# A change to a kernel

A Trainium2 kernel in Tile. Each change is traced through the code before it is run; then its result is given, and at the end why.

## The inputs

From the reference program:

~~~python
D_MODEL = 1024
BATCH = 1
SEQ = 1024
DEPTH = 1
GRID_W = 64
CTX_LEN = 256
D_MIX = D_MODEL
D_SSM = D_MIX // 2
SSM_HEADDIM = 64
SSM_HEADS = D_SSM // SSM_HEADDIM
SSM_STATE = 128
SSM_GROUPS = 2
SSM_CONV = 5
SSD_CHUNK = 128
XBC_DIM = D_SSM + 2 * SSM_GROUPS * SSM_STATE
D_CONV = D_MIX - D_SSM
CONV_WIDTH = 31
IN_COLS = D_SSM + XBC_DIM + 2 * SSM_HEADS + 2 * D_CONV
PEER_HEADS = 8
PEER_KEY_DIM = 256
N_KEYS = 128
N_EXPERTS = N_KEYS * N_KEYS
PEER_TOPK = 16
PEER_BLOCK = 128
EPS = 1e-6
kernel_name = "hymba_ssd_conformer_peer_dit_layer"
_first_inputs = setup_inputs
~~~

The reference program's inputs, by name, type and shape:

~~~text
x: float32 [1, 1024, 1024]
c: float32 [1, 1024]
ctx: float32 [1, 256, 1024]
c_ctx: float32 [1024]
ada_w: float32 [1, 1024, 6144]
ada_b: float32 [1, 6144]
norm1_w: float32 [1, 1024]
norm2_w: float32 [1, 1024]
w_in: float32 [1, 1024, 2576]
ssm_conv_w: float32 [1, 5, 1024]
ssm_conv_b: float32 [1, 1024]
ssm_dt_bias: float32 [1, 2, 8]
ssm_a_log: float32 [1, 2, 8]
ssm_d: float32 [1, 8]
ssm_norm_w: float32 [1, 512]
cfm_conv_w: float32 [1, 31, 512]
cfm_conv_b: float32 [1, 512]
cfm_ln_w: float32 [1, 512]
cfm_ln_b: float32 [1, 512]
w_out: float32 [1, 1024, 1024]
peer_wq: float32 [1, 1024, 2048]
peer_subkeys: float32 [1, 8, 2, 128, 128]
peer_u: float32 [1, 16384, 1024]
peer_v: float32 [1, 16384, 1024]
final_norm_w: float32 [1024]
~~~

## The kernel

This version passes the check below. Parts that the changes do not touch are left out, as marked.

~~~python
import math
from contextlib import ExitStack
import concourse.bass as bass
import concourse.tile as tile
from concourse import mybir
from concourse._compat import with_exitstack
F32 = mybir.dt.float32
F32R = mybir.dt.float32r
BF16 = mybir.dt.bfloat16
I32 = mybir.dt.int32
U32 = mybir.dt.uint32
AF = mybir.ActivationFunctionType
OP = mybir.AluOpType
PSUM = bass.MemoryType.PSUM
DRAM = bass.MemoryType.DRAM
P = 128
D = 1024
KD = D // P
T = 1024
NT = T // P
TC = 256
NTC = TC // P
TA = T + TC
NZ = NT + NTC
GW = 64
ROWS = T // GW
NH = 8
HD = 64
K5 = 5
K31 = 31
NEXP = 16384
TOPK = 16
EPS = 1e-6
NEG = -3.0e38
ND = 5
TD = ND * P
TH = TD // 2
NS = 7
NGB = 5
IN_US, OUT_US = 18, 11
GE = 8
SUMS = [(0, 1, 0, 16), (1, 2, 0, 8), (2, 3, 0, 5), (3, 4, 0, 4), (4, 5, 0, 3), (5, 8, 0, 2), (8, 16, 0, 1)]
UPPER = [(0, 1, 0, 8), (1, 2, 0, 4), (2, 4, 0, 2), (4, 8, 0, 1)]
LOWER = [(0, 1, 8, 16), (1, 2, 4, 8), (2, 3, 2, 5), (3, 4, 2, 4), (4, 5, 1, 3), (5, 8, 1, 2), (8, 16, 0, 1)]
NCAND, NUP = 50, 20
def pairs(pieces):
    return [(i, j) for i0, i1, j0, j1 in pieces for i in range(i0, i1) for j in range(j0, j1)]
def hi_lo(nc, hi, lo, src, eng=None):
    nc.scalar.activation(hi, src, AF.Copy)
    (eng or nc.vector).tensor_tensor(lo, src, hi.bitcast(F32), op=OP.subtract)
def mm3(nc, out, a, b, n, start=True, stop=True):
    for t, (i, j) in enumerate(((1, 0), (0, 1), (0, 0))):
        for k in range(n):
            nc.tensor.matmul(out, a(k)[i], b(k)[j], start=start and t == 0 and k == 0,
                             stop=stop and t == 2 and k == n - 1)
@with_exitstack
def layer_kernel(ctx, tc, A, dbg=None):
    nc = tc.nc
    dbg = dbg or (lambda name, ap: None)
    ctx.enter_context(tc.manual_schedule())
    glob = ctx.enter_context(tc.tile_pool(name="glob", bufs=1))
    small = ctx.enter_context(tc.tile_pool(name="small", bufs=2))
    dram = ctx.enter_context(tc.tile_pool(name="dram", bufs=1, space=DRAM))
    ident = glob.tile([P, P], F32, name="ident")
    nc.sync.dma_start(ident, A["consts"][:, 0])
    ones = glob.tile([P, P], F32, name="ones")
    nc.vector.memset(ones, 1.0)
    iot = glob.tile([P, P], F32, name="iot")
    nc.sync.dma_start(iot, A["iota"][:P].partition_broadcast(P))
    epsc = glob.tile([P, 1], F32, name="epsc")
    nc.vector.memset(epsc, EPS)
    def rsqrt(dst, src, scale, n):
        v, s, q = (small.tile([P, NZ], F32, name=f"rs{i}")[:, :n] for i in range(3))
        nc.vector.tensor_scalar(v, src, scale, EPS, op0=OP.mult, op1=OP.add)
        nc.scalar.activation(s, v, AF.Sqrt)
        nc.vector.reciprocal(s, s)
        nc.vector.tensor_tensor(q, s, s, op=OP.mult)
        nc.vector.tensor_tensor(q, q, v, op=OP.mult)
        nc.vector.tensor_scalar(q, q, -0.5, 1.5, op0=OP.mult, op1=OP.add)
        nc.vector.tensor_tensor(dst, q, s, op=OP.mult)
    s2c = glob.tile([P, KD], F32, name="s2c")
    b2c = glob.tile([P, KD], F32, name="b2c")
    n2c = glob.tile([P, KD], F32, name="n2c")
    adab = glob.tile([P, 48], F32, name="adab")
    sc = glob.tile([P, KD, 2], F32, name="sc")
    m_dram = dram.tile([D, 2048], F32, name="m_dram")
    row_dram = dram.tile([1, D], F32, name="row_dram")
    x1_dram = dram.tile([T, D], F32, name="x1_dram")
    h2n_dram = dram.tile([T - TD, D], F32, name="h2n_dram")
    sc_dram = dram.tile([NT - NS, 4, P, 512], F32, name="sc_dram")
    g_dram = dram.tile([ND, 2, P, P, P // 2], F32, name="g_dram")
# ... lines 92 to 94 left out
    nc.sync.dma_start(tri, A["consts"][:, 1:])
# ... lines 96 to 104 left out
    gater = mixp.tile([P, D], F32, name="gater")
# ... lines 106 to 110 left out
    lpr = bc_st.enter_context(tc.tile_pool(name="lpr", bufs=2))
    psL = bc_st.enter_context(tc.tile_pool(name="psL", bufs=1, space=PSUM))
    ada = A["ada_w"].rearrange("(k p) n -> p k n", p=P)
# ... lines 114 to 121 left out
    def load(n):
        if n < len(order):
            WT[n] = wp.tile([P, KD, P], F32, name="w", bufs=1)
            nc.sync.dma_start(WT[n], A["w_in_t"][order[n]])
    def split(n):
        if n < len(order):
            w = WT[n]
            WT[n] = wp.tile([P, KD, P], F32R, name="wh"), wp.tile([P, KD, P], F32R, name="wl")
            hi_lo(nc, *WT[n], w, nc.gpsimd)
# ... lines 131 to 139 left out
    with ExitStack() as st:
# ... lines 141 to 143 left out
        nc.sync.dma_start(cc, A["cc"])
        nc.sync.dma_start(adab, A["ada_b_c"])
        n1c = lp1.tile([P, KD], F32, name="n1c")
        nc.sync.dma_start(n1c, A["norm1_w_c"])
        nc.sync.dma_start(n2c, A["norm2_w_c"])
# ... lines 149 to 152 left out
        for j in range(8):
            raw.append(rawp.tile([P, KD, 256], F32, name=f"raw{j}"))
            if j == 4:
                for k in range(KD):
                    nc.sync.dma_start(xk[k], A["xT"][k * P:(k + 1) * P, :])
                nc.sync.dma_start(xc, A["ctxT"].rearrange("(k p) t -> p k t", p=P))
# ... lines 159 to 179 left out
        def columns(j2, pm):
            rw = lpr.tile([P, KD, P], F32, name="ld")[:2].rearrange("p k n -> p (k n)")
            pT = psB.tile([P, KD, 2], F32, name="pm")
            for j in range(2):
                sl = slice(j * 512, j * 512 + 512)
                nc.scalar.activation(rw[:, sl], pm[:, sl], AF.Copy)
            for k in range(KD):
                nc.tensor.transpose(pT[:, k], rw[:, k * P:(k + 1) * P], ident[:2, :2])
            o = slice(8 - j2 * 8, 16 - j2 * 8)
            nc.vector.tensor_tensor(modc[:, o], pT, adab[:, o, None].to_broadcast([P, KD, 2]), op=OP.add)
        pm = psA.tile([2, D], F32, name="pa")
# ... lines 191 to 198 left out
        load(0)
# ... lines 200 to 203 left out
        rsqrt(r1, ps, 1.0 / D, NZ)
        split(0)
        load(1)
        pm = psA.tile([2, D], F32, name="pa")
# ... lines 208 to 222 left out
    queue, later, spare, call = [], [], [0.0], [0]
    def beside(us):
        spare[0] += us
        call[0] += 1
        for run in (queue, later):
            for g in list(run):
                while spare[0] > 0:
                    t = next(g, None)
# ... lines 231 to 235 left out
                    spare[0] -= t
        spare[0] = min(spare[0], 0.0)
    ready, asked = {}, [0]
    def ask():
        while asked[0] < 24 and len(ready) < 2:
# ... lines 241 to 244 left out
    def modulation():
        nc.sync.dma_start(gater, A["ada_b"][2048:3072].partition_broadcast(P))
# ... lines 247 to 258 left out
        for j in range(24):
            while j not in ready:
                yield -1
            while last and last[0][0] < call[0]:
# ... lines 263 to 275 left out
        while last:
# ... lines 277 to 282 left out
    def key_products():
        def load(g):
            sk = s2p.tile([P, P], F32, name="sk")
            nc.sync.dma_start(h2T[:, g % KD], A["wqT"][g * P:(g + 1) * P, :])
            nc.sync.dma_start(sk, A["skT"][g])
            return h2T[:, g % KD], sk
        nxt = load(0)
        yield
        for g in range(16):
            wq, sk = nxt
            if g + 1 < 16:
                nxt = load(g + 1)
# ... lines 295 to 305 left out
        for k in (4, 5, 6, 7, 0, 1, 2, 3):
            nc.sync.dma_start(h2T[:, k], A["w_out"][k * P:(k + 1) * P, :])
    with ExitStack() as st:
        cp = st.enter_context(tc.tile_pool(name="cp", bufs=3))
# ... lines 310 to 312 left out
        nc.sync.dma_start(cw5, A["ssm_conv_w_c"])
        nc.sync.dma_start(an, A["a_log"].partition_broadcast(P))
        nc.sync.dma_start(dcol, A["ssm_d_c"])
        cb5 = c1.tile([P, 8], F32, name="cb5")
        nc.sync.dma_start(cb5, A["ssm_conv_b_c"])
        cw31 = c1.tile([P, 4, K31], F32, name="cw31")
        nc.sync.dma_start(cw31, A["cfm_conv_w_c"])
        cvec = c1.tile([P, 3, 4], F32, name="cvec")
        nc.sync.dma_start(cvec, A["cfm_vec_c"])
        dtb = c1.tile([P, 16], F32, name="dtb")
        nc.sync.dma_start(dtb, A["dt_bias"].partition_broadcast(P))
        cb31, lnw, lnb = (cvec[:, i] for i in range(3))
        def project(n, ctx_too):
            wh, wl = WT.pop(n)
            out = psA.tile([P, T], F32, name="pa")
            for half in range(2):
                sl = slice(half * 512, half * 512 + 512)
# ... lines 330 to 336 left out
        def conv31(i, uf):
            u, acc = uf.rearrange("p (r c) -> p r c", c=GW), cfm[:, i].rearrange("p (r c) -> p r c", c=GW)
            half = K31 // 2
            n = GW if i < 2 else ROWS
            for o in range(-half, half + 1):
# ... lines 342 to 344 left out
                wgt = cw31[:, i, half + o:half + o + 1]
                if i < 2:
                    nc.vector.scalar_tensor_tensor(acc[:, :, dst], u[:, :, src], wgt, acc[:, :, dst], op0=OP.mult, op1=OP.add)
                else:
                    nc.vector.scalar_tensor_tensor(acc[:, dst], u[:, src], wgt, acc[:, dst], op0=OP.mult, op1=OP.add)
# ... lines 350 to 355 left out
        def layer_norm():
            yield -1
            pmn = psA.tile([P, T], F32, name="pa")
            for i in range(4):
                for half in range(2):
                    sl = slice(half * 512, half * 512 + 512)
# ... lines 362 to 364 left out
            for i in range(4):
# ... lines 366 to 369 left out
                for half in range(2):
                    sl = slice(half * 512, half * 512 + 512)
                    nc.tensor.matmul(pvr[:, sl], ones, sq[:, sl], start=i == 0, stop=i == 3)
            yield -1
            rs = cp.tile([P, T], F32, name="t")
            nc.scalar.activation(rs, pvr, AF.Sqrt, bias=epsc, scale=1.0 / 512)
            nc.vector.reciprocal(rs, rs)
            yield 1.13
            for i in range(4):
                nc.vector.tensor_tensor(cfm[:, i], cfm[:, i], rs, op=OP.mult)
# ... lines 380 to 423 left out
        held = {}
        later.append(modulation())
        for n, c in enumerate(order):
            split(n + 1)
            load(n + 2)
# ... lines 429 to 449 left out
            elif c == 20:
# ... lines 451 to 457 left out
                next(queue[-1])
# ... lines 459 to 487 left out
    nc.sync.dma_start(lex, A["iota"][P:].partition_broadcast(P))
    gates = tops.tile([P, NT - ND, P], F32, name="gates")
    idx = tops.tile([P, NT - ND, P], I32, name="idx")
    sel = ExitStack()
    h2p = sel.enter_context(tc.tile_pool(name="h2p", bufs=1, side="right"))
    h2T = h2p.tile([P, KD, T], F32, name="h2T")
    y = xsT[:, :, :T]
    keys = key_products()
    def step_keys(n):
        for _ in range(n):
            next(keys, None)
    def cols(z):
        return slice(z * P, z * P + P) if z < NT else slice(T + 4 + (z - NT) * P, T + 4 + (z - NT) * P + P)
    with ExitStack() as st:
# ... lines 502 to 558 left out
        def spread(z):
            pf = s2p.tile([P, NH, P], F32, name="pf")
            pb = s2p.tile([P, NH, P], F32, name="pb", bufs=1)
            for d, (buf, half) in enumerate(((pf, upper), (pb, lower))):
                nc.gpsimd.tensor_tensor(buf, half[:, None].to_broadcast([P, NH, P]),
# ... lines 564 to 572 left out
        for n, (z, d) in enumerate(pre):
            nxt, far = None, iter(())
            if n + 1 < len(pre):
                zn = pre[n + 1][0]
                if zn in todo:
                    todo.remove(zn)
                    far = reach(zn, 1)
                    next(far)
# ... lines 581 to 590 left out
            next(far, None)
# ... lines 592 to 628 left out
        far = reach(0, 0)
        next(far)
        decays(0)
        next(far, None)
# ... lines 633 to 635 left out
        for z in range(NT):
            more = z + 1 < NT
            if more:
                far = reach(z + 1, 0)
                next(far)
# ... lines 641 to 647 left out
            if more:
                next(far, None)
# ... lines 650 to 665 left out
    def natural(blocks, ps, tp, name):
        for z, k4 in [(z, k4) for z in blocks for k4 in range(2)]:
            pt = ps.tile([P, 4, P], F32, name="pt")
            for a in range(4):
                nc.tensor.transpose(pt[:, a], h2T[:, k4 * 4 + a, z * P:(z + 1) * P], ident)
            hn = tp.tile([P, 4, P], F32, name=name)
            nc.scalar.activation(hn, pt, AF.Copy)
            nc.sync.dma_start(h2n_dram[(z - ND) * P:(z - ND + 1) * P, k4 * 512:k4 * 512 + 512],
                              hn.rearrange("p k t -> p (k t)"))
            yield
    with ExitStack() as st:
# ... lines 677 to 683 left out
        nc.sync.dma_start(nw, A["ssm_norm_w_c"])
        woh = op1.tile([P, KD, D], F32R, name="woh")
        wol = op1.tile([P, KD, D], F32R, name="wol")
# ... lines 687 to 704 left out
        def second(z):
            xr = op2.tile([P, D], F32, name="xr", bufs=3)
            nc.sync.dma_start(xr, A["x"][z * P:z * P + P, :])
# ... lines 708 to 721 left out
        def multiply(z, half, x1):
            xr, cath, catl = B[z]
            cs = slice(half * 512, half * 512 + 512)
            p = psO.tile([P, 512], F32, name="po")
            for k0 in (4, 0):
                mm3(nc, p, lambda k: (cath[:, k0 + k], catl[:, k0 + k]), lambda k: (woh[:, k0 + k, cs], wol[:, k0 + k, cs]), 4,
                    start=k0 == 4, stop=k0 == 0)
            return p
        def residual(z, half, x1, p):
            cs = slice(half * 512, half * 512 + 512)
            nc.vector.tensor_tensor(x1[:, cs], p, gater[:, cs], op=OP.mult)
            nc.vector.tensor_tensor(x1[:, cs], x1[:, cs], B[z][0][:, cs], op=OP.add)
        def norm2(z, x1):
            xr = B[z][0]
            nc.sync.dma_start(x1_dram[z * P:(z + 1) * P], x1)
            ss = op2.tile([P, 1], F32, name="ss")
            nc.scalar.activation(xr, x1, AF.Square, accum_out=ss)
            rsqrt(r2[:, z:z + 1], ss, 1.0 / D, 1)
            nc.scalar.activation(xr, x1, AF.Copy, scale=r2[:, z:z + 1])
        def modulate2(z):
            xr = B.pop(z)[0]
            sl = slice(z * P, z * P + P)
            for k4 in range(2):
# ... lines 745 to 748 left out
                for a in range(4):
                    k = k4 * 4 + a
                    if k4:
                        nc.vector.tensor_scalar(h2T[:, k, sl], pt[:, a], s2c[:, k:k + 1], b2c[:, k:k + 1], op0=OP.mult, op1=OP.add)
                    else:
                        nc.scalar.activation(h2T[:, k, sl], pt[:, a], AF.Identity, bias=b2c[:, k:k + 1], scale=s2c[:, k:k + 1])
        G = {}
        def gate_load(j):
            G[j] = op2.tile([P, KD, P], F32, name="gw", bufs=1)
            G["row"] = op2.tile([P, P], F32, name="grow")
            nc.sync.dma_start(G["row"][:1], A["ada_b"][None, 5120 + j * P:5248 + j * P])
# ... lines 760 to 765 left out
        def gate_row(j):
# ... lines 767 to 775 left out
            nc.sync.dma_start(row_dram[:, j * P:j * P + P], g)
# ... lines 777 to 781 left out
        for k in (4, 5, 6, 7, 0, 1, 2, 3):
            hi_lo(nc, woh[:, k], wol[:, k], h2T[:, k], nc.gpsimd if k % 2 else None)
# ... lines 784 to 787 left out
        for z in range(NT):
            x1 = op2.tile([P, D], F32, name="x1")
# ... lines 790 to 797 left out
            if z + 1 == NT:
                for _ in natural([ND], psT, op2, "sq"):
                    pass
            p = multiply(z, 1, x1)
            gate_row((z - 1) % NT)
            if z + 1 < NT:
                gate_load(z)
            if z + 2 < NT:
                squares(z + 2)
            if z + 1 < NT:
                first(z + 1)
            if z == NT - 1:
                out_st.close()
                mp = scr_st.enter_context(tc.tile_pool(name="mp", bufs=1, side="right"))
                m = mp.tile([P, KD, 2048], F32, name="m")
                for hh in range(4):
                    cs = slice(hh * 512, hh * 512 + 512)
                    nc.sync.dma_start(m[:, :, cs], m_dram.rearrange("(k p) n -> p k n", p=P)[:, :, cs])
                residual(z, 1, x1, p)
            if z:
                modulate2(z - 1)
            if z < NT - 1:
                residual(z, 1, x1, p)
            norm2(z, x1)
            if z + 1 < NT:
                gate_sum(z)
        for _ in natural([ND + 1], psT, op2, "sq"):
            pass
        ps_st.close()
        psQ = scr_st.enter_context(tc.tile_pool(name="psQ", bufs=3, space=PSUM, side="right"))
        SC = {}
        def score(z, hh):
            ps = psQ.tile([P, 512], F32, name="pq")
            for k in range(KD):
                nc.tensor.matmul(ps, h2T[:, k, z * P:(z + 1) * P], m[:, k, hh * 512:hh * 512 + 512],
                                 start=k == 0, stop=k == KD - 1)
                if k % 2 and k < KD - 1:
                    yield
            yield
            SC[z, hh] = spl.tile([P, 4, P], F32, name="s")
            nc.scalar.activation(SC[z, hh].rearrange("p a b -> p (a b)"), ps, AF.Copy)
            if z >= NS:
                nc.sync.dma_start(sc_dram[z - NS, hh], SC.pop((z, hh)).rearrange("p a b -> p (a b)"))
        begun = [score(0, hh) for hh in range(0)]
        for g in begun:
            for _ in range(4):
                next(g)
        modulate2(NT - 1)
    mix.close()
    dbg("h2T", h2T)
    late = ExitStack()
# ... lines 849 to 860 stand in the diff
        for t, (x, y) in enumerate(((uh, hl2), (ul, hh2), (uh, hh2))):
            for half in range(2):
                for k in range(KD):
                    nc.tensor.matmul(pa[half], x[:, k], y[:, k, half * TH:half * TH + TH],
                                     start=t == 0 and k == 0, stop=t == 2 and k == KD - 1)
        return pa
    def prepare():
        U[0], U[1] = load_u(0), load_u(1)
        for _ in range(2):
            yield
        uh, ul = split_u(U.pop(0))
        pa = done[0] = [psA.tile([P, TH], F32, name="pa") for _ in range(2)]
        for k in range(KD):
            hi_lo(nc, hh2[:, k], hl2[:, k], h2T[:, k, :TD], nc.gpsimd if k % 2 else None)
            yield
            for half in range(2):
                for t, (x, y) in enumerate(((uh, hl2), (ul, hh2), (uh, hh2))):
                    nc.tensor.matmul(pa[half], x[:, k], y[:, k, half * TH:half * TH + TH],
                                     start=t == 0 and k == 0, stop=t == 2 and k == KD - 1)
        U[2] = load_u(2)
        U[1] = split_u(U[1])
        U[3] = load_u(3)
        yield
    done = {}
    def select(z, tp, nh, scores, put):
        def together(chains):
            for c in zip(*chains):
                for f in c:
                    f()
                yield len(c)
        def top16(v8, i8, src, tmp):
            return [lambda: nc.vector.max(v8[:, 0:8], src),
                    lambda: nc.vector.max_index(i8[:, 0:8], v8[:, 0:8], src),
                    lambda: nc.vector.match_replace(tmp, v8[:, 0:8], src, NEG),
                    lambda: nc.vector.max(v8[:, 8:16], tmp),
                    lambda: nc.vector.max_index(i8[:, 8:16], v8[:, 8:16], tmp)]
        def stair(eng, src, c, pieces):
            o = 0
            for i0, i1, j0, j1 in pieces:
                w, n = i1 - i0, j1 - j0
                eng.tensor_tensor(c[:, :, o:o + w * n].rearrange("p h (a b) -> p h a b", b=n),
                                  src[:, :, 0, i0:i1, None].to_broadcast([P, nh, w, n]),
                                  src[:, :, 1, None, j0:j1].to_broadcast([P, nh, w, n]), op=OP.add)
                o += w * n
        for h0 in range(0, NH, nh):
            v = tp.tile([P, nh, 2, TOPK], F32, name="v", bufs=1)
            ix = tp.tile([P, nh, 2, TOPK], U32, name="ix", bufs=1)
            for hh in range(nh // 2):
                s = scores(z, h0 // 2 + hh)
                for q in (0, 1):
                    for n in together([top16(v[:, 2 * hh + q, p], ix[:, 2 * hh + q, p], s[:, 2 * q + p],
                                             tp.tile([P, P], F32, name="scr", bufs=2)) for p in range(2)]):
# ... lines 913 to 926 left out
            def place(n):
                while len(pend) > n:
                    q, oh = pend.pop(0)
                    for i, o in enumerate(oh):
                        nc.vector.tensor_reduce(ef[:, q, i * 8:i * 8 + 8], o, axis=mybir.AxisListType.X, op=OP.add)
            for q2 in range(0, nh, 2):
# ... lines 933 to 936 left out
                for q in (q2, q2 + 1):
                    oh = tp.tile([P, 8, NUP + NCAND], F32, name="oh").rearrange("p a b -> p (a b)")
                    oh = [o.rearrange("p (a b) -> p a b", a=8) for o in (oh[:, :8 * NUP], oh[:, 8 * NUP:])]
                    for i, o in enumerate(oh):
# ... lines 941 to 955 left out
            nc.vector.tensor_reduce(sm, eb, axis=mybir.AxisListType.X, op=OP.add)
            nc.vector.reciprocal(sm, sm)
            nc.vector.tensor_tensor(gt, eb, sm[:, :, None].to_broadcast([P, nh, TOPK]), op=OP.mult)
            if z >= ND:
                nc.vector.tensor_copy(idx[:, z - ND, h0 * TOPK:(h0 + nh) * TOPK], ef.rearrange("p h k -> p (h k)"))
# ... lines 961 to 963 left out
    with ExitStack() as st:
        tp2 = st.enter_context(tc.tile_pool(name="tp2", bufs=2))
# ... lines 966 to 973 left out
        def tick(us):
            clock[0] += us
            while clock[1] < clock[0]:
                next(ahead, None)
                clock[1] += 1.75
            while clock[2] < clock[0]:
                clock[2] += 1.0
                if fill and next(fill[0], fill) is fill:
                    fill.pop(0)
        def scores():
            nonlocal e1, e2, psA, hh2, hl2
            extra = [(z, hh) for z in range(NS, NT) for hh in range(4)]
            for z in range(NS):
                for hh in range(4):
                    while len(SC) > 2:
                        yield
                    yield from begun.pop(0) if begun else score(z, hh)
# ... lines 991 to 997 left out
            e1 = late.enter_context(tc.tile_pool(name="e1", bufs=1, side="right"))
            e2 = late.enter_context(tc.tile_pool(name="e2", bufs=2, side="right"))
            psA = late.enter_context(tc.tile_pool(name="psE", bufs=3, space=PSUM, side="right"))
            hh2 = e1.tile([P, KD, TD], F32R, name="hh2")
            hl2 = e1.tile([P, KD, TD], F32R, name="hl2")
            yield from prepare()
        ahead = scores()
        def scored(z, hh):
            while (z, hh) not in SC:
                next(ahead)
            return SC.pop((z, hh))
        EG = {}
        def put(z, h0):
            EG[z] = (tp2.tile([P, NH, TOPK], F32, name="ef", bufs=3),
                     heads(gates[:, z - ND], 0, NH) if z >= ND else tp2.tile([P, NH, TOPK], F32, name="gt", bufs=3))
            return EG[z]
        def gate_matrix(z, ef, gt):
            e2 = tp2.tile([P, 2, P], F32, name="e2", bufs=1)
            ei = e2[:, 0].bitcast(I32)
            nc.vector.tensor_copy(ei, ef)
            nc.vector.tensor_scalar(ei, ei, P - 1, None, op0=OP.bitwise_and)
            nc.vector.tensor_copy(e2[:, 1], ei)
            nc.vector.tensor_tensor(e2[:, 0], ef, e2[:, 1], op=OP.subtract)
            nc.vector.tensor_scalar(e2[:, 0], e2[:, 0], 1.0 / P, None, op0=OP.mult)
            yield
            pt = psT.tile([P, 3, P], F32, name="pt")
            for j, src in enumerate((e2[:, 0], gt, e2[:, 1])):
# ... lines 1025 to 1036 left out
            def store(t4, pg):
                if t4 % 16 == 0:
                    stg[0] = gst.tile([P, P, P // 2], F32, name="stg")
                o = t4 % 16 * 4
                nc.scalar.activation(stg[0][:, :, o:o + 4].rearrange("p i t -> p t i"), pg, AF.Copy)
                if t4 % 16 == 15:
                    nc.sync.dma_start(g_dram[z, t4 // 16], stg[0])
            def second(t4):
                ts = slice(t4 * 4, t4 * 4 + 4)
                ob = tp2.tile([P, P, 4], BF16, name="ob", bufs=3)
                nc.vector.tensor_tensor(ob, iotx, tb[:, None, ts].to_broadcast([P, P, 4]), op=OP.is_equal)
                o2 = tp2.tile([P, 4, P], F32, name="o2", bufs=4)
                nc.gpsimd.tensor_tensor(o2.rearrange("p t j -> p j t"), ob, tr[:, 1, None, ts].to_broadcast([P, P, 4]), op=OP.mult)
                return t4, o2
            def first(t4, o2):
                o1 = tp2.tile([P, 4, P], F32, name="o1")
                if t4 % 4 < 3:
                    nc.vector.tensor_tensor(o1, iot[:, None].to_broadcast([P, 4, P]),
                                            tr[:, 0, t4 * 4:t4 * 4 + 4, None].to_broadcast([P, 4, P]), op=OP.is_equal)
                else:
                    for j in range(4):
                        t = t4 * 4 + j
                        nc.scalar.activation(o1[:, j], iot, AF.Abs, bias=tr[:, 0, t:t + 1], scale=-1.0)
                    nc.scalar.activation(o1, o1, AF.Relu, bias=ones[:, 0:1], scale=-1.0)
                return t4, o1, o2
            stg = [None]
            got = [None] * 3
            for t4 in range(P // 4 + 3):
                if got[2]:
                    store(*got[2])
                got = [second(t4) if t4 < P // 4 else None, got[0] and first(*got[0]), got[1] and outer(*got[1])]
                yield
        fill.append(natural(range(ND + 2, NT), psT, tp2, "o1"))
        for z in range(NS):
            for us in select(z, tp2, NH, scored, put):
                tick(us)
            if z < ND:
                fill.append(gate_matrix(z, *(t.rearrange("p h k -> p (h k)") for t in EG.pop(z))))
        for f in fill:
            for _ in f:
                next(ahead, None)
        for _ in ahead:
            pass
    with ExitStack() as st:
        ep2 = st.enter_context(tc.tile_pool(name="ep2", bufs=2))
        tp1 = st.enter_context(tc.tile_pool(name="tp1", bufs=1))
        wpl = st.enter_context(tc.tile_pool(name="wpl", bufs=GE + 1))
        gp = st.enter_context(tc.tile_pool(name="gp", bufs=NGB))
        psV = st.enter_context(tc.tile_pool(name="psV", bufs=1, space=PSUM))
        acc = h2T[:, :ND]
        h2, ac, fw = (h2T[:, ND + i] for i in range(3))
        nc.sync.dma_start(fw, A["final_norm_w"].partition_broadcast(P))
        def finish(z, a):
            xt = gp.tile([P, D], F32, name="gr")
            nc.sync.dma_start(xt, x1_dram[z * P:(z + 1) * P, :])
            rw = gp.tile([P, D], F32, name="gr")
            nc.sync.dma_start(rw, row_dram[0].partition_broadcast(P))
            for _ in range(5):
                yield
            nc.vector.tensor_tensor(a, a, rw, op=OP.mult)
            yield
            nc.vector.tensor_tensor(a, a, xt, op=OP.add)
            yield
            sf = ep2.tile([P, 2], F32, name="sf")
            nc.scalar.activation(xt, a, AF.Square, accum_out=sf[:, 0:1])
            yield
            rsqrt(sf[:, 1:2], sf[:, 0:1], 1.0 / D, 1)
            yield
            nc.vector.scalar_tensor_tensor(a, a, sf[:, 1:2], fw, op0=OP.mult, op1=OP.mult)
            nc.sync.dma_start(A["out"][z * P:(z + 1) * P, :], a)
        def gathered():
            asks = [(t, b, e) for b in range(NT - ND) for t in ("peer_u", "peer_v") for e in range(P)]
            rows, done = [], iter(())
            def ask():
                if asks:
                    t, b, e = asks.pop(0)
                    g = gp.tile([P, D], F32, name="gr")
                    nc.gpsimd.indirect_dma_start(out=g, out_offset=None, in_=A[t],
                                                 in_offset=bass.IndirectOffsetOnAxis(ap=idx[:, b, e:e + 1], axis=0))
                    rows.append(g)
            nc.sync.dma_start(h2, h2n_dram[:P, :])
            for _ in range(NGB - 2):
                ask()
            for b in range(NT - ND):
                act = ep2.tile([P, P], F32, name="act")
                wv = ep2.tile([P, P], F32, name="wv")
                def gate(e, n):
                    for q in range(4):
                        qs = slice(q * 32, q * 32 + 32)
                        if e == q * 32 + 36:
                            nc.scalar.activation(wv[:, qs], act[:, qs], AF.Gelu)
                        if e == q * 32 + 39:
                            nc.vector.tensor_tensor(wv[:, qs], wv[:, qs], gates[:, b, qs], op=OP.mult)
                for e in range(P):
                    ask()
                    g = rows.pop(0)
                    nc.vector.scalar_tensor_tensor(g, g, 1.0, h2, op0=OP.mult, op1=OP.mult, accum_out=act[:, e:e + 1])
                    gate(e, b)
                    next(done, None)
                    yield
                if b + 1 < NT - ND:
                    nc.sync.dma_start(h2, h2n_dram[(b + 1) * P:(b + 2) * P, :])
                for e in range(P):
                    ask()
                    g = rows.pop(0)
                    if e == 0:
                        nc.vector.tensor_scalar(ac, g, wv[:, 0:1], None, op0=OP.mult)
                    else:
                        nc.vector.scalar_tensor_tensor(ac, g, wv[:, e:e + 1], ac, op0=OP.mult, op1=OP.add)
                    gate(P + e, b)
                    yield
                dbg(f"peer{ND + b}", ac)
                done = finish(ND + b, ac)
            yield from done
        steps = gathered()
        units = [0, 0]
        SE = {}
        def bring(z, hh):
            SE[z, hh] = tp1.tile([P, 4, P], F32, name="s", bufs=2)
            nc.sync.dma_start(SE[z, hh].rearrange("p a b -> p (a b)"), sc_dram[z - NS, hh])
        def scored(z, hh):
            n = z * 4 + hh + 1
            if n < NT * 4:
                bring(n // 4, n % 4)
            return SE.pop((z, hh))
        def put(z, h0):
            return tp1.tile([P, 2, TOPK], F32, name="ef"), heads(gates[:, z - ND], h0, 2)
        def choosing():
            bring(NS, 0)
            for z in range(NS, NT):
                yield from select(z, tp1, 2, scored, put)
        choice = choosing()
        def advance(n, us):
            for _ in range(n):
                next(choice, None)
            units[0] += us
            while units[1] * (NEXP // P * (IN_US + 2 * OUT_US) - 3 * IN_US) < units[0] * ((NT - ND) * 2 * P + 20):
                next(steps, None)
                units[1] += 1
        W = {}
        class In:
            def __init__(self, e):
                self.e = e
            def load(self):
                if self.e > 3:
                    U[self.e] = load_u(self.e)
                if self.e % 2 == 0:
                    In.gm = ep2.tile([P, ND * 2, 2, P // 2], F32, name="gm")
                    nc.sync.dma_start(In.gm, g_dram[:, :, :, self.e:self.e + 2].rearrange("b h p i t -> p (b h) i t"))
                self.gm = In.gm[:, :, self.e % 2]
            def split(self):
                if self.e > 3:
                    U[self.e] = split_u(U[self.e])
            def mm(self):
                if self.e in done:
                    self.pa = done.pop(self.e)
                else:
                    self.pa = multiply_u(*U.pop(self.e), [psA.tile([P, TH], F32, name="pa") for _ in range(2)])
                    advance(2, IN_US)
            def post(self):
                self.ga = ep2.tile([P, TD], F32, name="ga")
                for half in range(2):
                    nc.scalar.activation(self.ga[:, half * TH:half * TH + TH], self.pa[half], AF.Gelu)
            def weigh(self):
                ga = self.ga.rearrange("p (b t) -> p b t", t=P // 2)
                nc.vector.tensor_tensor(ga, ga, self.gm, op=OP.mult)
                W[self.e] = wpl.tile([P, TD], F32R, name="wh"), wpl.tile([P, TD], F32R, name="wl")
                nc.scalar.activation(W[self.e][0], self.ga, AF.Copy)
            def low(self):
                wh, wl = W[self.e]
                nc.vector.tensor_tensor(wl, self.ga, wh.bitcast(F32), op=OP.subtract)
        class Out:
            def __init__(self, g, half, i):
                self.g, self.half, self.i, self.e = g, half, i, g * GE + i
                self.cs = slice(half * 512, half * 512 + 512)
            def load(self):
                self.v = ep2.tile([P, 512], F32, name="v")
                nc.sync.dma_start(self.v, A["peer_v"][self.e * P:(self.e + 1) * P, self.cs])
            def split(self):
                self.vh = ep2.tile([P, 512], F32R, name="vh")
                self.vl = ep2.tile([P, 512], F32R, name="vl")
                hi_lo(nc, self.vh, self.vl, self.v)
            def mm(self):
                i = self.i
                if i == 0:
                    Out.pv = [psV.tile([P, 512], F32, name=f"pv{t}") for t in range(ND)]
                wh, wl = W[self.e]
                for t in range(ND):
                    sl = slice(t * P, t * P + P)
                    nc.tensor.matmul(Out.pv[t], wl[:, sl], self.vh, start=i == 0, stop=False)
                    nc.tensor.matmul(Out.pv[t], wh[:, sl], self.vl, start=False, stop=False)
                    nc.tensor.matmul(Out.pv[t], wh[:, sl], self.vh, start=False, stop=i == GE - 1)
                self.sum()
                advance(1, OUT_US)
            def sum(self):
                if self.i < GE - 1:
                    return
                last = self.g == NG - 1
                for t in range(ND):
                    a = acc[:, t, self.cs]
                    if self.g == 0:
                        nc.scalar.activation(a, Out.pv[t], AF.Copy)
                    elif last:
                        nc.vector.tensor_tensor(X[t][:, self.cs], Out.pv[t], Out.rw[:, self.cs], op=OP.mult)
                        if self.half:
                            self.close(t)
                    else:
                        nc.vector.tensor_tensor(a, a, Out.pv[t], op=OP.add)
                if last and not self.half:
                    for t in range(ND):
                        self.close(t)
            def close(self, t):
                a, x = acc[:, t, self.cs], X[t][:, self.cs]
                nc.vector.tensor_tensor(a, a, x, op=OP.add)
                nc.scalar.activation(x, a, AF.Square, accum_out=Out.sf[:, self.half, t:t + 1])
                if t < 2:
                    nc.gpsimd.tensor_tensor(x, a, fw[:, self.cs], op=OP.mult)
            def post(self):
                if self.g == NG - 1 and not self.half and self.i < ND:
# ... lines 1256 to 1264 stand in the diff
        X = {}
        NG = NEXP // P // GE
        seq = [In(i) for i in range(GE)]
        for g in range(NG):
            seq += [Out(g, 0, i) for i in range(GE)]
            if g + 1 < NG:
                seq += [In((g + 1) * GE + i) for i in range(1)]
            seq += [Out(g, 1, i) for i in range(GE)]
            if g + 1 < NG:
                seq += [In((g + 1) * GE + i) for i in range(1, GE)]
        early = [psV.tile([P, 512], F32, name=f"pv{i}")[:, :TH] for i in range(4)]
        for e in (1, 2):
            if e > 1:
                U[e] = split_u(U[e])
            done[e] = multiply_u(*U.pop(e), early[2 * e - 2:2 * e])
        U[3] = split_u(U[3])
        for x in seq[:2]:
            x.load()
        for n, x in enumerate(seq):
            if n + 2 < len(seq):
                seq[n + 2].load()
            if n + 1 < len(seq):
                seq[n + 1].split()
            before = seq[n - 1] if n and isinstance(seq[n - 1], In) else None
            if before:
                before.weigh()
            x.mm()
            if before:
                before.low()
            x.post()
        for _ in steps:
            pass
        dbg("idx", idx)
        dbg("gates", gates)
        for z in range(ND):
            dbg(f"peer{z}", acc[:, z])
        rs = ep2.tile([P, ND], F32, name="rsd")
        nc.vector.tensor_tensor(Out.sf[:, 0], Out.sf[:, 0], Out.sf[:, 1], op=OP.add)
        rsqrt(rs, Out.sf[:, 0], 1.0 / D, ND)
        for t in range(ND):
            if t < 2:
                nc.scalar.activation(acc[:, t], X[t], AF.Copy, scale=rs[:, t:t + 1])
            else:
                nc.vector.scalar_tensor_tensor(acc[:, t], acc[:, t], rs[:, t:t + 1], fw, op0=OP.mult, op1=OP.mult)
            nc.sync.dma_start(A["out"][t * P:(t + 1) * P, :], acc[:, t])
    late.close()
    sel.close()
def layout(inputs):
    import numpy as np
    i = {k: np.asarray(v) for k, v in inputs.items()}
    c = np.ascontiguousarray
    def col(a, n):
        return c(a.reshape(n, P).T)
    w_in = i["w_in"][0]
    order = np.concatenate([np.arange(0, 1536), np.arange(1552, 2576)])
    wt = np.zeros((21, P, KD, P), np.float32)
    wt[:20] = w_in[:, order].reshape(KD, P, 20, P).transpose(2, 1, 0, 3)
    wt[20, :, :, :16] = w_in[:, 1536:1552].reshape(KD, P, 16).transpose(1, 0, 2)
    tri = np.arange(P)
    consts = np.stack([np.eye(P), tri[:, None] <= tri[None], tri[:, None] >= tri[None], tri[:, None] < tri[None],
                       tri[:, None] > tri[None]], 1).astype(np.float32)
    return {
        "consts": consts,
        "iota": np.array([*range(P), *(pairs(SUMS).index(x) for x in pairs(UPPER + LOWER))], np.float32),
        "x": c(i["x"][0]), "xT": c(i["x"][0].T), "ctx": c(i["ctx"][0]), "ctxT": c(i["ctx"][0].T),
        "cc": c(np.stack([i["c"][0], i["c_ctx"]], 1).reshape(KD, P, 2).transpose(1, 0, 2)),
        "ada_w": i["ada_w"][0], "ada_b": i["ada_b"][0], "ada_b_c": col(i["ada_b"][0], 48),
        "norm1_w_c": col(i["norm1_w"][0], KD), "norm2_w_c": col(i["norm2_w"][0], KD), "norm2_w": i["norm2_w"][0],
        "w_in_t": wt,
        "ssm_conv_w_c": c(i["ssm_conv_w"][0].reshape(K5, 8, P).transpose(2, 1, 0)),
        "ssm_conv_b_c": col(i["ssm_conv_b"][0], 8),
        "dt_bias": c(i["ssm_dt_bias"][0].reshape(16)), "a_log": c(i["ssm_a_log"][0].reshape(16)),
        "ssm_d_c": c(np.repeat(i["ssm_d"][0], HD).reshape(4, P).T),
        "ssm_norm_w_c": col(i["ssm_norm_w"][0], 4),
        "cfm_conv_w_c": c(i["cfm_conv_w"][0].reshape(K31, 4, P).transpose(2, 1, 0)),
        "cfm_vec_c": c(np.stack([i["cfm_conv_b"][0], i["cfm_ln_w"][0], i["cfm_ln_b"][0]]).reshape(3, 4, P).transpose(2, 0, 1)),
        "w_out": i["w_out"][0],
        "wqT": c(i["peer_wq"][0].T),
        "skT": c(i["peer_subkeys"][0].reshape(16, P, P).transpose(0, 2, 1)),
        "peer_u": i["peer_u"][0], "peer_ut": c(i["peer_u"][0].reshape(P, P, KD, P).transpose(0, 3, 2, 1)),
        "peer_v": i["peer_v"][0],
        "final_norm_w": i["final_norm_w"],
    }
def kernel(**inputs):
    import numpy as _np
    import concourse.bacc as _bacc
    from concourse.bass_utils import run_bass_kernel_spmd as _run
    nc = _bacc.Bacc("TRN2", target_bir_lowering=False, num_devices=1)
    arrays, aps = {}, {}
    for name, a in layout(inputs).items():
        a = _np.ascontiguousarray(a)
        arrays[f"in_{name}_dram"] = a
        aps[name] = nc.dram_tensor(f"in_{name}_dram", a.shape, mybir.dt.from_np(a.dtype), kind="ExternalInput").ap()
    aps["out"] = nc.dram_tensor("out_0_dram", (T, D), F32, kind="ExternalOutput").ap()
    with tile.TileContext(nc) as tc:
        layer_kernel(tc, aps)
    r = _run(nc, [arrays], core_ids=[0])
    return r.results[0]["out_0_dram"].reshape(1, T, D)
~~~

## The check

Each version is built for the chip and then run in the instruction-level simulator with its race detector on. The run must end, and the outputs must be finite and agree with the reference within bounds. A version can fail by a data race, a semaphore race, a deadlock, NaN or inf, wrong values, a read of memory that it has not written, or a refusal by the build. The simulator fills memory that was never written with NaN and refuses most reads of bytes that still belong to an earlier tile. Tile gives a tile its slot at its first write; tiles of one tag take their slots in the order in which the code first writes them, while other ready work may be reordered; a deadlock over slots is found when the kernel is built.

## Change 1, to the kernel above

~~~diff
--- before.py
+++ after.py
@@ -849,12 +849,12 @@
     e1 = e2 = hh2 = hl2 = None
     U = {}
     def load_u(e):
-        u = e2.tile([P, KD, P], F32, name="u")
+        u = e2.tile([P, KD, P], F32, name=f"u{e % 2}", bufs=1)
         nc.sync.dma_start(u, A["peer_ut"][e])
         return u
     def split_u(u):
         uh = e2.tile([P, KD, P], F32R, name="uh")
-        ul = e2.tile([P, KD, P], F32R, name="ul")
+        ul = e2.tile([P, KD, P], F32R, name=u.tensor.name[:2], bufs=1)
         hi_lo(nc, uh, ul, u, nc.gpsimd)
         return uh, ul
     def multiply_u(uh, ul, pa):
@@ -1256,9 +1256,9 @@
                     t = self.i
                     if t == 0:
                         Out.sf = ep2.tile([P, 2, ND], F32, name="sfd")
-                        Out.rw = e2.tile([P, D], F32, name="u")
+                        Out.rw = e2.tile([P, D], F32, name="u1",bufs=1)
                         nc.sync.dma_start(Out.rw, row_dram[0].partition_broadcast(P))
-                    X[t] = e2.tile([P, D], F32, name=("u", "uh", "uh", "ul", "ul")[t])
+                    X[t] = e2.tile([P, D], F32, name=("uh", "uh", "u0", "u1","u0")[t], **({"bufs":1} if t>1 else {}))
                     nc.sync.dma_start(X[t], x1_dram[t * P:(t + 1) * P, :])
                     nc.gpsimd.tensor_tensor(acc[:, t], acc[:, t], Out.rw, op=OP.mult)
                     nc.gpsimd.tensor_tensor(acc[:, t], acc[:, t], X[t], op=OP.add)
~~~

### Trace

1. The diff, hunk by hunk.
   - `load_u`: tag `u` with two slots becomes `u0` or `u1` by parity of `e`, each with `bufs=1`. The shape is still [P, 8, 128] F32, 4096 bytes per partition.
   - `split_u`: `ul` loses tag `ul` (two slots) and takes tag `u.tensor.name[:2]` with `bufs=1`.
   - `Out.post`: `Out.rw` moves from `u` to `u1`. X[0..4] move from `u, uh, uh, ul, ul` to `uh, uh, u0, u1, u0`, the last three with `bufs=1`.

2. Space. The `e2` pool had 2+2+2 slots of 4096 bytes. It now has `u0` 1, `u1` 1 and `uh` 2, so four slots, 8192 bytes fewer. Space cannot be the failure.

3. What string does `u.tensor.name[:2]` give? If the tensor keeps the given name as its prefix, it gives `u0` or `u1`, the only reading under which this line and the X names fit together. The name-making code is not printed, so a prefix added by the pool cannot be excluded. The X tags are literals, so step 6 does not depend on this.

4. First trip, in `prepare`. `U[0], U[1] = load_u(0), load_u(1)` has its DMAs fill `u0` with tile A and `u1` with tile B. Then `split_u(U.pop(0))` runs `hi_lo(nc, uh, ul, u, nc.gpsimd)`.
   - ScalarE: `nc.scalar.activation(hi, src, AF.Copy)` reads A and writes `uh`. It proceeds.
   - GpSimd: `tensor_tensor(lo, src, hi.bitcast(F32), op=OP.subtract)` reads A and is the first write of `ul`, call it A2, tag `u0`.

5. Can A2 have its slot at that instruction? `u0` has one slot and A owns it. A is released only after all its accessors, and this subtract is one of them. The slot must be free before the subtract, and A is free only after the subtract. Elementwise in-place arithmetic would be harmless on the engine, but here A and A2 are two tiles, not one tile written in place. The instruction waits on itself. Under the reading of step 3 the cycle closes at e = 0. The same happens for B at e = 1, and for e = 2, a middle e = 64 and e = 127.

6. Do the X tiles close independently? Last group, g = 15, half 0.
   - i = 0: `Out.rw` is first written in `u1`. X[0] takes a `uh` slot.
   - i = 1: X[1] takes the other `uh` slot. i = 2: X[2] takes `u0`.
   - i = 3: X[3] is first written by `nc.sync.dma_start(X[t], x1_dram[...])` with tag `u1`, which `Out.rw` owns. `Out.rw` is still read at i = 3 and i = 4 by `acc[:, t] * Out.rw`, and in `sum` at i = 7 of both halves by `nc.vector.tensor_tensor(X[t][:, self.cs], Out.pv[t], Out.rw[:, self.cs], op=OP.mult)`.
   - With t = 3 that multiply writes X[3] and reads `Out.rw` in one instruction. X[3] must have the slot and `Out.rw` must not have been released: a cycle whatever the order of other work.

7. X[4] on `u0`, held by X[2]. X[2] is last touched in `close(2)` of half 1. The half-0 `sum` multiplies into X[4] before that, and `close(4)` of half 0 precedes the half-1 accesses on VectorE, whose instructions `tc.manual_schedule()` keeps in written order. X[4] needs X[2] gone, while X[2]'s last uses sit behind X[4]'s. This is a further cycle.

8. X[0] and X[1] on `uh`. Both slots were last held by `uh` of e = 126 and e = 127. Their matmuls come before this group's Out units: the last In units are appended after `Out(14, 1, ...)`. `mm` pops each pair and no later code reads them. X[0] and X[1] obtain slots, and both stay live to the end with no third claimant.

9. Is a use of stale bytes met before the cycle? No first write into a held slot is issued until release, so neither the NaN fill nor the earlier-tile check is reached. Operand legality does not change: the subtract still reads SBUF F32 and F32R bits and writes F32R in SBUF, with no PSUM operand on GpSimd. The X DMAs are SBUF destinations of [P, 1024] F32.

10. Weighing. The self-wait at the first `split_u` comes first, given the name prefix. The `Out.rw`/X[3] cycle and the X[2]/X[4] cycle rest only on literal tags and `bufs=1`. All are slot waits that hold on every schedule, and such waits are found when the kernel is built. The forecast is a deadlock over slots; what stays uncertain is whether the builder has some unprinted handling of an output that takes its input's slot, which would still leave steps 6 and 7.

Verdict before the run: it deadlocks (chance of passing: 4 in 100).

### Result

The version deadlocked.

~~~text
DeadlockException: Deadlock detected!
Tile u0_8650 (needed by I-8652, InstTensorTensor from kernel.py::50) is waiting for a slot of tag 'u0' (without tag= or offset=, a tile's tag is its name) of pool 'e2' (bufs=1); all of that tag's slots are held by u0_8583.
If the tiles on a line above must be live at the same time, raise bufs= for their tag or give some of them another tag.
  line 1359, in kernel: with tile.TileContext(nc) as tc:
~~~

## Trying a fix

Step 5 found it: I-8652, the subtract at line 50, first writes u0_8650 (`ul`) and reads u0_8583 (`u`), which holds the only `u0` slot. The repair needs one tile overwritten in place. Steps 6 and 7 give two more cycles, so two of the last six tiles need other dead slots.

~~~diff
--- before.py
+++ after.py
@@ -850,12 +850,11 @@
     U = {}
     def load_u(e):
-        u = e2.tile([P, KD, P], F32, name=f"u{e % 2}", bufs=1)
-        nc.sync.dma_start(u, A["peer_ut"][e])
+        u = e2.tile([P, KD, P], F32R, name=f"u{e % 2}", bufs=1)
+        nc.sync.dma_start(u.bitcast(F32), A["peer_ut"][e])
         return u
     def split_u(u):
         uh = e2.tile([P, KD, P], F32R, name="uh")
-        ul = e2.tile([P, KD, P], F32R, name=u.tensor.name[:2], bufs=1)
-        hi_lo(nc, uh, ul, u, nc.gpsimd)
-        return uh, ul
+        hi_lo(nc, uh, u, u.bitcast(F32), nc.gpsimd)
+        return uh, u
     def multiply_u(uh, ul, pa):
         for t, (x, y) in enumerate(((uh, hl2), (ul, hh2), (uh, hh2))):
@@ -880,5 +879,4 @@
         U[2] = load_u(2)
         U[1] = split_u(U[1])
-        U[3] = load_u(3)
         yield
     done = {}
@@ -1257,7 +1255,8 @@
                     if t == 0:
                         Out.sf = ep2.tile([P, 2, ND], F32, name="sfd")
-                        Out.rw = e2.tile([P, D], F32, name="u1",bufs=1)
+                        Out.rw = e1.tile([P, D], F32, name="hh2")
                         nc.sync.dma_start(Out.rw, row_dram[0].partition_broadcast(P))
-                    X[t] = e2.tile([P, D], F32, name=("uh", "uh", "u0", "u1","u0")[t], **({"bufs":1} if t>1 else {}))
+                    X[t] = (e1 if t == 4 else e2).tile([P, D], F32, name=("uh", "uh", "u0", "u1", "hl2")[t],
+                                                       bufs=2 if t < 2 else 1)
                     nc.sync.dma_start(X[t], x1_dram[t * P:(t + 1) * P, :])
                     nc.gpsimd.tensor_tensor(acc[:, t], acc[:, t], Out.rw, op=OP.mult)
@@ -1278,10 +1277,8 @@
                 U[e] = split_u(U[e])
             done[e] = multiply_u(*U.pop(e), early[2 * e - 2:2 * e])
-        U[3] = split_u(U[3])
+        U[3] = split_u(load_u(3))
         for x in seq[:2]:
             x.load()
         for n, x in enumerate(seq):
-            if n + 2 < len(seq):
-                seq[n + 2].load()
             if n + 1 < len(seq):
                 seq[n + 1].split()
@@ -1290,4 +1287,6 @@
                 before.weigh()
             x.mm()
+            if n + 2 < len(seq):
+                seq[n + 2].load()
             if before:
                 before.low()
~~~

The subtract now overwrites its own tile, so no second `u0` or `u1` tile waits. That tile lives until its matmuls, so each load of the same parity, tile 3 included, moves behind them. The last six tiles get six slots: four in `e2`, plus those of `hh2` and `hl2`, dead after unit 127. `e2` keeps its four slots of 4096 bytes. The main risk is whether the build accepts an F32R matmul operand whose tile a DMA first fills through an F32 view. Chance of passing: 77 in 100.

The patched version was refused by the build.

~~~text
DOES NOT COMPILE: [INTERNAL_ERROR] [NCC_INLA001] Unhandled exception with message: === BIR verification failed ===
Reason: Instruction output is consumed by FP32r matmult I-8689 but is not rounded to FP32r
Instruction: I-8584
Opcode: DMACopy
Instruction Source: (DMACopy: I-8584)Source Kernel "kernel:"File "kernel.py",line 853
Output index: 0
Argument AP:
Access Pattern: [[1024,128],[1,1024]]
Offset: 0
Memory Location: {u0_8583}@SB<0,135904>(128x4096)#Internal DebugInfo: <u0_8583||[128, 8, 128]>
[cut]
~~~

### A second try, on top of the first

The deadlock is gone; the first patch's in-place form was wrong and brought this refusal. I-8584, the `DMACopy` at line 853, fills u0_8583 through an F32 view, and FP32r matmul I-8689 consumes that memory location as the low half. The build wants every writer of it rounded to FP32r; the subtract's rounded output does not excuse the DMA. The rest is cut. So raw weights and low half must be two tiles in two slots. Two single slots suffice without parity: `u0` for the raw tile, free after its split, and `u1` for the low half, free after its matmuls. Each split must then follow the previous unit's matmuls, and each load the previous split. `prepare`, whose loads of units 1 and 2 come too early, and the main loop both need that order.

~~~diff
--- before.py
+++ after.py
@@ -850,11 +850,12 @@
     U = {}
     def load_u(e):
-        u = e2.tile([P, KD, P], F32R, name=f"u{e % 2}", bufs=1)
-        nc.sync.dma_start(u.bitcast(F32), A["peer_ut"][e])
+        u = e2.tile([P, KD, P], F32, name="u0", bufs=1)
+        nc.sync.dma_start(u, A["peer_ut"][e])
         return u
     def split_u(u):
         uh = e2.tile([P, KD, P], F32R, name="uh")
-        hi_lo(nc, uh, u, u.bitcast(F32), nc.gpsimd)
-        return uh, u
+        ul = e2.tile([P, KD, P], F32R, name="u1", bufs=1)
+        hi_lo(nc, uh, ul, u, nc.gpsimd)
+        return uh, ul
     def multiply_u(uh, ul, pa):
         for t, (x, y) in enumerate(((uh, hl2), (ul, hh2), (uh, hh2))):
@@ -865,8 +866,9 @@
         return pa
     def prepare():
-        U[0], U[1] = load_u(0), load_u(1)
+        U[0] = load_u(0)
         for _ in range(2):
             yield
         uh, ul = split_u(U.pop(0))
+        U[1] = load_u(1)
         pa = done[0] = [psA.tile([P, TH], F32, name="pa") for _ in range(2)]
         for k in range(KD):
@@ -877,6 +879,6 @@
                     nc.tensor.matmul(pa[half], x[:, k], y[:, k, half * TH:half * TH + TH],
                                      start=t == 0 and k == 0, stop=t == 2 and k == KD - 1)
+        U[1] = split_u(U[1])
         U[2] = load_u(2)
-        U[1] = split_u(U[1])
         yield
     done = {}
@@ -1281,10 +1283,10 @@
             x.load()
         for n, x in enumerate(seq):
-            if n + 1 < len(seq):
-                seq[n + 1].split()
             before = seq[n - 1] if n and isinstance(seq[n - 1], In) else None
             if before:
                 before.weigh()
             x.mm()
+            if n + 1 < len(seq):
+                seq[n + 1].split()
             if n + 2 < len(seq):
                 seq[n + 2].load()
~~~

The low half is an F32R tile written only by the rounding subtract, and the DMA fills a separate F32 tile. Every new `u0` or `u1` tile comes in code order after the last use of the one before, from unit 0 to 127. `e2` still has four slots of 4096 bytes. The final tiles keep their six distinct slots. The remaining risk is the F32 tiles in the `hh2` and `hl2` slots, whose build check the cut message may have hidden. Chance of passing: 87 in 100.

The patched version passed the check.

The run confirms separate raw and low tiles in two single slots, with four slots kept in `e2`; the patched version was not run on a chip. This cures the fault. It gives up the parity tags and the split ahead of `x.mm()`, and moves `Out` loads and splits needlessly. "Each split must then follow" is unproven as code order: in the passing kernel `In(4).load` precedes `weigh` of unit 1, whose `gm` slot it takes.

## Why change 1 failed

A tile takes its slot at its first write, by the check's text, and gives it up only after its last accessor. An instruction that reads one tile and first writes another therefore needs two slots, which one tag with `bufs=1` cannot supply. Before the change `u` and `ul` were separate tags with two slots each from the pool's `bufs=2`.

The first try met a second rule: the build refuses an FP32r matmul operand whose memory location is also written by a DMA from a kernel input that does not round to FP32r. Sharing one tile between the DMA and the subtract avoids the slot wait but breaks that rule. Before the change the DMA filled an F32 tile and the matmuls read a separate F32R tile.

On a chip. The build stops while the instructions are being ordered, so no program exists and nothing reaches a chip.

The trace in hindsight. Step 5 decided it, fed by the tile lives of step 4.

Step 3 rested on an unprinted naming rule. The message settles it: the waiting result tile bears the prefix `u0`, so the prefix is kept. The doubt in step 10 about an output that may take its input's slot is settled too, since the builder treated them as two tiles.

The two further cycles, `Out.rw` against `X[3]` in step 6 and `X[2]` against `X[4]` in step 7, were not met in a run, because the first build stopped earlier. The patched version has neither: `Out.rw` and `X[4]` use the slots of `hh2` and `hl2`.

To carry over. When a change makes a computed tile share a tag with its own source, count the slots at the instruction that reads one and first writes the other: with `bufs=1` it waits on itself. Before merging the two into one tile, check every writer of that tile too: an FP32r matmul operand that a DMA from a kernel input fills unrounded is refused.
